# A change to a kernel

A Trainium2 kernel in Tile. Each change is traced through the code before it is run; then its result is given, and at the end why.

## The inputs

From the reference program:

~~~python
D_MODEL = 1024
BATCH = 1
SEQ = 512
DEPTH = 1
DEC_BATCH = 8
DEC_SEQ = 16
PAST_LEN = 512
CHUNK = 64
LEFT_CHUNKS = 8
ATTN_REACH = LEFT_CHUNKS * CHUNK
D_SSM = D_MODEL // 2
D_ATTN = D_MODEL // 2
HEAD_DIM = 64
N_HEADS = D_ATTN // HEAD_DIM
MAX_REL = 128
N_REL = 2 * MAX_REL + 1
SSM_GROUP = 16
N_GROUPS = D_SSM // SSM_GROUP
SSM_STATE = 64
DT_MIN = 0.001
DT_MAX = 0.1
D_FF = ((8 * D_MODEL // 3 + 255) // 256) * 256
CONV_W = 3
D_IN = D_SSM + 3 * D_ATTN + 2 * D_MODEL
RMS_EPS = 1e-6
MASK_VALUE = -1e30
kernel_name = 'hybrid_s5_chunk_attn_convglu_stream_step'
~~~

The reference program's inputs, by name, type and shape:

~~~text
x_prompt: float32 [1, 512, 1024]
x_sample: float32 [8, 16, 1024]
state_ssm_re: float32 [1, 8, 32, 64]
state_ssm_im: float32 [1, 8, 32, 64]
cache_attn_k: float32 [1, 8, 512, 8, 64]
cache_attn_v: float32 [1, 8, 512, 8, 64]
cache_conv: float32 [1, 8, 2, 2816]
g_mix: float32 [1, 1024]
w_in: float32 [1, 1024, 4096]
ssm_lambda_re: float32 [1, 32, 64]
ssm_lambda_im: float32 [1, 32, 64]
ssm_log_dt: float32 [1, 32]
ssm_b_re: float32 [1, 32, 64, 16]
ssm_b_im: float32 [1, 32, 64, 16]
ssm_c_re: float32 [1, 32, 16, 64]
ssm_c_im: float32 [1, 32, 16, 64]
ssm_d: float32 [1, 32, 16]
w_ssm_glu: float32 [1, 512, 2048]
attn_rel_bias: float32 [1, 8, 257]
w_attn_up: float32 [1, 512, 1024]
w_o: float32 [1, 1024, 1024]
g_ffn: float32 [1, 1024]
w_up: float32 [1, 1024, 5632]
conv_w: float32 [1, 3, 2816]
conv_b: float32 [1, 2816]
w_down: float32 [1, 2816, 1024]
g_final: float32 [1024]
~~~

## The kernel

This version passes the check below. Parts that the changes do not touch are left out, as marked.

~~~python
import numpy as np
import concourse.bass as bass
import concourse.bacc as bacc
import concourse.tile as tile
from concourse import mybir
from concourse.bass_utils import run_bass_kernel_spmd
from contextlib import ExitStack
F32 = mybir.dt.float32
F32R = mybir.dt.float32r
I32 = mybir.dt.int32
AF = mybir.ActivationFunctionType
OP = mybir.AluOpType
PSUM = bass.MemoryType.PSUM
DRAM = bass.MemoryType.DRAM
T, NS, TS = 640, 8, 16
HT = 320
D, DFF = 1024, 2816
KD, KF = 8, 22
NC_ = 80
NEG = -1e30
EPS = 1e-6
MAGIC = 12582912.0
PARTS = (8, 8, 6)
SEG_A = 384
U_U, U_V, U_K, U_Q, U_GS, U_GA = 0, 4, 8, 12, 16, 24
U_GLU, U_UP, U_O, U_F = 32, 40, 44, 52
N_UNITS = 118
C_GM, C_GF, C_GO, C_CW, C_CB = 0, 8, 16, 24, 90
N_VEC = 112
def body(nc, tc, d, ctx):
    E = ctx.enter_context
    const = E(tc.tile_pool(name="const", bufs=1))
    wp = E(tc.tile_pool(name="wp", bufs=2))
    heap = E(tc.tile_pool(name="heap", bufs=45))
    psb = E(tc.tile_pool(name="psb", bufs=2, space=PSUM))
    pss = E(tc.tile_pool(name="pss", bufs=1, space=PSUM))
    dram = E(tc.tile_pool(name="dram", bufs=1, space=DRAM))
    E(tc.manual_schedule())
    V, A, G, PE, S = nc.vector, nc.scalar, nc.gpsimd, nc.tensor, nc.sync
    uid = [0]
    def nm(s):
        uid[0] += 1
        return f"{s}{uid[0]}"
    def ht(dt=F32, w=T):
        return heap.tile([128, w], dt, tag="T", name=nm("h"))
    def bigps():
        return psb.tile([128, 2, 512], F32, tag="big", name=nm("pb"))
    def smps(tag):
        return pss.tile([128, 512], F32, tag=tag, name=nm(tag))
    def two(t):
        return t.rearrange("p (h t) -> p h t", h=2)
    def vcol(c):
        return vec[:, c:c + 1]
    ident = const.tile([128, 128], F32, name="ident")
    ones = const.tile([128, 128], F32, name="ones")
    vec = const.tile([128, N_VEC], F32, name="vec")
    hist = const.tile([128, KF, NS, 2], F32, name="hist")
    RS = const.tile([128, T], F32, name="RS")
    rst = const.tile([128, 8], F32, name="rst")
    eps = const.tile([128, 1], F32, name="eps")
    nc.scalar.dma_start(vec, d["vec"])
    G.memset(ones, 1.0)
    warm = smps("sX")
# ... lines 64 to 67 left out
    G.affine_select(out=ident, in_=ident, pattern=[[-1, 128]], compare_op=OP.not_equal, fill=1.0,
                    base=0, channel_multiplier=1)
    raws, pairs = {}, {}
    def load(u):
        if u < N_UNITS:
            raws[u] = wp.tile([128, 1024], F32, tag="wr", bufs=3, name=nm("wr"))
            S.dma_start(raws[u], d["w"][u])
    res_pool = [None]
    def split_hi(u):
        if u < N_UNITS:
            if res_pool[0] is not None and u < N_UNITS - 2:
                hi = res_pool[0].tile([128, 1024], F32R, tag="rh", name=nm("rh"))
                lo = res_pool[0].tile([128, 1024], F32R, tag="rl", name=nm("rl"))
            else:
                hi = wp.tile([128, 1024], F32R, tag="wh", name=nm("wh"))
                lo = wp.tile([128, 1024], F32R, tag="wl", name=nm("wl"))
            pairs[u] = (hi, lo)
            A.activation(hi, raws[u], AF.Copy)
    def split_lo(u):
        if u < N_UNITS:
            hi, lo = pairs[u]
            V.tensor_tensor(lo, raws[u], hi.bitcast(F32), op=OP.subtract)
    def mm(ps, lhs, rhs, start, stop):
        PE.matmul(ps, lhs, rhs, start=start, stop=stop)
    def mm3(ps, u, b, x, start, stop):
        hi, lo = (z[:, b * 128:b * 128 + 128] for z in pairs[u])
        xh, xl = x
        hs = (slice(0, HT), slice(HT, T))
        for h in range(2):
            mm(ps[:, h, :HT], hi, xh[:, hs[h]], start, False)
        for h in range(2):
            mm(ps[:, h, :HT], hi, xl[:, hs[h]], False, False)
        for h in range(2):
            mm(ps[:, h, :HT], lo, xh[:, hs[h]], False, stop)
    clock = [0]
    events = {}
    def later(n, fn):
        events.setdefault(clock[0] + n, []).append(fn)
    side = [None, 0.0, 1.0]
    def tick():
        while clock[0] in events:
            for fn in events.pop(clock[0]):
                fn()
        if side[0] is not None:
            side[1] += side[2]
            while side[1] >= 1.0 and side[0] is not None:
                side[1] -= 1.0
                if next(side[0], "end") == "end":
                    side[0] = None
        clock[0] += 1
    def slot(u, segs):
        later(0, lambda: load(u + 3))
        later(0, lambda: split_hi(u + 1))
        later(2, lambda: split_lo(u + 1))
        for s in segs:
            tick()
            s()
    def split_into(dst, src, scale, d_hi, d_lo):
        hi, lo = dst
        def f_hi():
            if scale is None:
                A.activation(hi, src, AF.Copy)
            else:
                A.activation(hi, src, AF.Copy, scale=scale)
        def f_lo():
            if scale is None:
                V.tensor_tensor(lo, src, hi.bitcast(F32), op=OP.subtract)
            else:
                V.scalar_tensor_tensor(lo, src, scale, hi.bitcast(F32), op0=OP.mult, op1=OP.subtract)
        later(d_hi, f_hi)
        later(d_lo, f_lo)
    def pair(pool=None):
        if pool is None:
            return (ht(F32R), ht(F32R))
        return tuple(pool.tile([128, T], F32R, tag="ce", name=nm("ce"), bufs=4) for _ in range(2))
    def stat_steps(pool, accs, out, col, n, tags):
        p1 = smps(tags[0])
        v = pool.tile([128, 5], F32, tag="sv", name=nm("sv"), bufs=2)
        psums = []
        r = pool.tile([128, 5], F32, tag="sr", name=nm("sr"), bufs=2)
        y = rst[:, col:col + n]
        def s0():
            for t in range(n):
                for i, a in enumerate(accs):
                    mm(p1[:, 2 * t:2 * t + 2], a[:, t * 128:t * 128 + 128], ones[:, 0:2], i == 0,
                       i == len(accs) - 1)
            A.activation(r[:, :n], p1[:, 0:2 * n:2], AF.Sqrt, scale=1.0 / D, bias=eps)
            V.tensor_scalar(v[:, :n], p1[:, 0:2 * n:2], -0.5 / D, -0.5 * EPS, op0=OP.mult, op1=OP.add)
        def s1():
            V.reciprocal(y, r[:, :n])
            V.tensor_tensor(r[:, :n], y, y, op=OP.mult)
            V.tensor_tensor(r[:, :n], r[:, :n], v[:, :n], op=OP.mult)
            V.scalar_tensor_tensor(y, r[:, :n], 1.5, y, op0=OP.add, op1=OP.mult)
        def s2():
            for i in range(0, n, 4):
                p2 = smps(tags[1 + i // 4])
                m = min(4, n - i)
                for t in range(m):
                    c = col + i + t
                    mm(p2[:, t * 128:t * 128 + 128], rst[:, c:c + 1].to_broadcast([128, 128]), ident,
                       True, True)
                if out is not None:
                    A.activation(out[:, i * 128:(i + m) * 128], p2[:, 0:m * 128], AF.Copy)
                psums.append(p2)
            return psums
        return s0, s1, s2
    usc = [dram.tile([128, 8 * NC_], F32, name=f"us{f}") for f in range(4)]
    ysc = [dram.tile([128, 8 * NC_], F32, name=f"ys{f}") for f in range(4)]
    Ut = []
    def shuffled(t):
        return (t.rearrange("(j h) (g c) -> j h g c", j=8, g=8).rearrange("j h g c -> (h g) j c"))
    def scan_order(t):
        p = t.rearrange("p (j c) -> p c j", j=8)
        s = t.rearrange("p (j c) -> p j c", j=8)[:, :, 0:16].rearrange("p j (i n) -> p n i j", i=2)
        return p[:, 16:80, :], s
    def cj(a):
        return a.rearrange("p (c j) -> p c j", j=8)
    def nij(a):
        return a.rearrange("p (n i j) -> p n i j", n=8, i=2)
    def u_evac(f, ps):
        ev = ht()
        pv, sv = scan_order(ev)
        V.tensor_tensor(pv[:, 0:40, :], cj(ps[:, 0, 0:320]), cj(RS[:, 0:320]), op=OP.mult)
        V.tensor_tensor(pv[:, 40:64, :], cj(ps[:, 1, 0:192]), cj(RS[:, 320:512]), op=OP.mult)
        V.tensor_tensor(sv, nij(ps[:, 1, 192:320]), nij(RS[:, 512:640]), op=OP.mult)
        G.dma_start(shuffled(usc[f]), ev.rearrange("p (j c) -> p j c", j=8))
        u = ht()
        G.dma_start(u, usc[f])
        Ut.append(u.rearrange("p (g c) -> p g c", g=8))
    def paced(ops, budget):
        acc = 0.0
        for cost, fn in ops:
            if acc and acc + cost > budget:
                yield
                acc = 0.0
            acc += cost
            fn()
        yield
    def s5():
        st = ExitStack()
        sp = st.enter_context(tc.tile_pool(name="ssm", bufs=1))
        ops = []
        def rec(cost, f, *a, **k):
            ops.append((cost, lambda: f(*a, **k)))
        def small(n=16, dt=F32):
            return sp.tile([128, n], dt, name=nm("sm"))
        lam = sp.tile([128, 3, 16], F32, name="lam")
        bm = sp.tile([128, 2, 16, 16], F32, name="bm")
        cm = sp.tile([128, 2, 16, 16], F32, name="cm")
        SV = sp.tile([128, 2, 16, 89], F32, name="SV")
        dd = ht(F32, 512)
        for t, n in ((lam, "lam"), (bm, "b"), (cm, "c"), (dd, "dd")):
            S.dma_start(t, d[n])
        S.dma_start(SV[:, :, :, 0:8], d["s0"])
        S.dma_start(hist, d["hist"])
        yield
        C0 = 0.11
        def mul(o, a, b, c=C0):
            rec(c, V.tensor_tensor, o, a, b, op=OP.mult)
        def add(o, a, b, c=C0):
            rec(c, V.tensor_tensor, o, a, b, op=OP.add)
        def sub(o, a, b, c=C0):
            rec(c, V.tensor_tensor, o, a, b, op=OP.subtract)
        def ts(o, i, s1, s2, op0, op1=None):
            if op1 is None:
                rec(C0, V.tensor_scalar, o, i, s1, None, op0=op0)
            else:
                rec(C0, V.tensor_scalar, o, i, s1, s2, op0=op0, op1=op1)
        def stt(o, a, s, b, op0, op1, c=C0):
            rec(c, V.scalar_tensor_tensor, o, a, s, b, op0=op0, op1=op1)
        def exp_(x):
# ... lines 239 to 292 left out
        PW = sp.tile([128, 2, 9, 16], F32, name="PW")
# ... lines 294 to 298 left out
        tq = sp.tile([128, 4, 16], F32, name="tq")
# ... lines 300 to 311 left out
        PR = sp.tile([128, 2, 16, 8], F32, name="PR")
        PF = sp.tile([128, 2, 16, 8], F32, name="PF")
        L4 = sp.tile([128, 4, 2, 2, 16], F32, name="L4")
        scr = [ht() for _ in range(2)]
        for c in range(2):
            rec(0, A.activation, PR[:, c].rearrange("p g j -> p j g"), PW[:, c, 7::-1, :], AF.Copy)
            rec(0, A.activation, PF[:, c].rearrange("p g j -> p j g"), PW[:, c, 1:9, :], AF.Copy)
        lr, li = PW[:, 0, 8, :], PW[:, 1, 8, :]
        sq2 = small()
        for l in range(4):
            if l:
# ... lines 323 to 334 left out
        Bc = sp.tile([128, 2, 16], F32, name="Bc")
# ... lines 336 to 343 left out
        add(Bc[:, 0, :], Bc[:, 0, :], t1)
        mul(Bc[:, 1, :], ai, lre)
        mul(t1, ar, lim)
        sub(Bc[:, 1, :], Bc[:, 1, :], t1)
        for c in range(2):
            mul(Bc[:, c, :], Bc[:, c, :], iv)
        def cmul(o_re, o_im, a, b, t, cost, neg_im=False):
            mul(t, a[1], b[1], cost)
            mul(o_re, a[0], b[0], cost)
            sub(o_re, o_re, t, cost)
            mul(t, a[0], b[1], cost)
            mul(o_im, a[1], b[0], cost)
            if neg_im:
                f = "p a b c -> p (a b c)"
                stt(o_im.rearrange(f), o_im.rearrange(f), -1.0, t.rearrange(f), OP.mult, OP.subtract, cost)
            else:
                add(o_im, o_im, t, cost)
        bb = sp.tile([128, 2, 16, 16], F32, name="bb")
        tb = sp.tile([128, 512], F32, tag="tb", name=nm("tb"), bufs=2)
        cmul(bb[:, 0], bb[:, 1], [bm[:, c] for c in range(2)],
             [Bc[:, c, :, None].to_broadcast([128, 16, 16]) for c in range(2)],
             tb[:, 0:256].rearrange("p (a b) -> p a b", a=16), 0.33)
        Cb = [ht(F32, 512).rearrange("p (g x) -> p g x", g=16) for c in range(2)]
        for c in range(2):
            rec(0, G.memset, Cb[c], 0.0)
            for g2 in range(2):
                s = slice(g2 * 64, g2 * 64 + 64)
                rec(0, A.activation, Cb[c][s, :, g2 * 16:g2 * 16 + 16], cm[s, c], AF.Copy, scale=(1.0, -1.0)[c])
        rec(C0, V.memset, SV[:, :, :, 16:17], 0.0)
        yield from paced(ops, 0.5)
        T0p = smps("sP")
        w1s, wts = {}, {}
        def w1_ops(q):
            del ops[:]
            w1 = sp.tile([128, 2, 4, 8, 16], F32, tag="w", name=nm("w1"), bufs=3)
            tb = sp.tile([128, 512], F32, tag="tb", name=nm("tb"), bufs=2)
            g4 = slice(4 * q, 4 * q + 4)
            cmul(w1[:, 0], w1[:, 1],
                 [PR[:, c, g4, :, None].to_broadcast([128, 4, 8, 16]) for c in range(2)],
                 [bb[:, c, g4, None, :].to_broadcast([128, 4, 8, 16]) for c in range(2)],
                 tb.rearrange("p (a b c) -> p a b c", a=4, b=8), 0.6)
            w1s[q] = w1.rearrange("p c g j h -> p c g (j h)")
            return list(ops)
        def tr(q, c):
            if c == 0:
                wts[q] = sp.tile([128, 2, 4, 128], F32, tag="wt", name=nm("wt"), bufs=2)
            ps = smps("sT")
            for g in range(4):
                PE.transpose(ps[:, g * 128:(g + 1) * 128], w1s[q][:, c, g, :], ident)
            A.activation(wts[q][:, c].rearrange("p g x -> p (g x)"), ps, AF.Copy)
        def resp(q):
            for c in range(2):
                for g in range(4):
                    PE.matmul(T0p[32 * g:32 * g + 32, q * 128:q * 128 + 128], Cb[c][:, 4 * q + g, :],
                              w1s[q][:, c, g, :], start=(c == 0), stop=(c == 1), tile_position=(0, 32 * g))
        def vin(q, gg):
            ps = smps("sS")
            pv = ps[:, 0:320].rearrange("p (g c s) -> p g c s", g=2, c=2)
# ... lines 402 to 410 left out
            A.activation(o[:, :, :, 81:89], pv[:, :, :, 8:16], AF.Copy)
        def thunks(*fs):
            return [(0.25, f) for f in fs]
        al = w1_ops(0) + w1_ops(1) + w1_ops(2) + w1_ops(3)
# ... lines 415 to 425 left out
        kts, w2s = {}, {}
        T0t = ht(F32, 512)
        def t0():
            ps = smps("sT")
            for q in range(4):
                PE.transpose(ps[:, q * 128:q * 128 + 128], T0t[:, q * 128:q * 128 + 128], ident)
            V.tensor_tensor(T0, ps, dd, op=OP.add)
        def shift(q):
            ks = sp.tile([128, 8, 8, 16], F32, tag="ks", name=nm("ks"), bufs=2)
            G.memset(ks, 0.0)
            for j in range(8):
                G.dma_start(ks[0:16 * (j + 1), j].rearrange("p g h -> p (g h)"),
                            T0[16 * (7 - j):128, q * 128:q * 128 + 128])
            kts[q] = ks
        def kt(q):
            k = sp.tile([128, 8, 8, 16], F32, tag="wt", name=nm("KT"), bufs=2)
            A.activation(k.rearrange("p g j h -> p j g h"), kts[q], AF.Copy)
            kts[q] = k.rearrange("p g j h -> p g (j h)")
        def w2_ops(q):
            del ops[:]
            w2 = sp.tile([128, 2, 4, 8, 16], F32, tag="w", name=nm("w2"), bufs=3)
            tb = sp.tile([128, 512], F32, tag="tb", name=nm("tb"), bufs=2)
            g4 = slice(4 * q, 4 * q + 4)
            cmul(w2[:, 0], w2[:, 1],
                 [PF[:, c, g4, :, None].to_broadcast([128, 4, 8, 16]) for c in range(2)],
                 [cm[:, c, g4, None, :].to_broadcast([128, 4, 8, 16]) for c in range(2)],
                 tb.rearrange("p (a b c) -> p a b c", a=4, b=8), 0.6, neg_im=True)
            w2s[q] = w2.rearrange("p c g j h -> p c g (j h)")
            return list(ops)
        A.activation(T0t, T0p, AF.Copy)
        yield
        yield
        t0()
        yield
        shift(0)
        shift(1)
        yield from paced(w2_ops(0), 0.7)
        def comb(dst, src, n, stride, lv):
            res = []
            if n > 16:
                return (comb(dst, src, 16, stride, lv)
                        + comb(dst + 16 * stride, src + 16 * stride, n - 16, stride, lv))
            o = SV[:, :, :, dst:dst + (n - 1) * stride + 1:stride]
            p = [t_[:, 0:32 * n].rearrange("p (y g n) -> p y g n", y=2, g=16) for t_ in (scr[0], scr[1])]
            for x in range(2):
                i = SV[:, x:x + 1, :, src:src + (n - 1) * stride + 1:stride].to_broadcast([128, 2, 16, n])
                l = L4[:, lv, x, :, :, None].to_broadcast([128, 2, 16, n])
                res.append((0.09 + n * 0.033, lambda x=x, i=i, l=l: V.tensor_tensor(p[x], i, l, op=OP.mult)))
            for x in range(2):
                res.append((0.19 + n * 0.033, lambda x=x: V.tensor_tensor(o, o, p[x], op=OP.add)))
            return res
# ... lines 477 to 487 left out
        seq += comb(81, 8, 8, 1, 0)
        w = w2_ops(1)
        yield from paced(seq, 0.6)
        yield from paced(w, 0.6)
        kt(0)
        G.dma_start(d["o_s"], SV[:, :, :, 80:89])
        yos = {}
        def yout(q, gg):
            if gg == 0:
                yos[q] = ht()
            ps = smps(("sS", "sX")[gg])
            for g in range(4):
                s = slice(gg * 64, gg * 64 + 64)
                o = ps[:, g * 80:(g + 1) * 80]
                mm(o, kts[q][:, 2 * g + gg, :], Ut[q][:, 2 * g + gg, :], True, False)
                for c in range(2):
                    mm(o, w2s[q][s, c, g, :], SV[s, c, 4 * q + g, 0:80], False, c == 1)
            A.activation(yos[q].rearrange("p (g a c) -> p g a c", g=4, a=2)[:, :, gg, :],
                         ps[:, 0:320].rearrange("p (g c) -> p g c", g=4), AF.Copy)
        for q in range(4):
            w = w2_ops(q + 2) if q < 2 else []
            post = thunks(lambda q=q: yout(q, 0), lambda q=q: yout(q, 1))
            if q < 2:
                post[1:1] = thunks(lambda q=q: shift(q + 2))
            if q < 3:
                post += thunks(lambda q=q: kt(q + 1))
            yield from paced([x for pr in zip(post, w) for x in pr] + w[len(post):] + post[len(w):], 0.7)
            G.dma_start(ysc[q], yos[q])
        st.close()
    vt_, qT, kT, yh, att = [], [], [], [], []
    def attention():
        st = ExitStack()
        ap_ = st.enter_context(tc.tile_pool(name="attn", bufs=2))
        att.extend(qT)
        plan = {}
        cnt = [0]
        def evac(o, i):
            cnt[0] += 1
            if cnt[0] % 2:
                A.activation(o, i, AF.Copy)
            else:
                V.tensor_copy(o, i)
        QB = ap_.tile([128, 4, NS, 2, TS], F32, name="QB", bufs=1)
        G.memset(QB, 0.0)
        for hp in range(4):
            for h2 in range(2):
                s = slice(64 * h2, 64 * h2 + 64)
                V.tensor_copy(QB[s, hp, :, h2, :], qT[hp][s, 512:640].rearrange("p (n i) -> p n i", n=8))
            yield
        def exps(sb, w, mx):
            V.tensor_scalar(mx[:, 2:3], mx[:, 1:2], -1.0, None, op0=OP.mult)
            e = ap_.tile([128, T], F32, tag="e", name=nm("e"), bufs=4)
            A.activation(e[:, :w], sb[:, :w], AF.Exp, bias=mx[:, 2:3], accum_out=mx[:, 3:4])
            return e
        def tiles():
            sb = ap_.tile([128, T], F32, tag="sb", name=nm("sb"))
            mx = ap_.tile([128, 8], F32, tag="mx", name=nm("mx"), bufs=6)
            return sb, mx
        def at(t, fn):
            plan.setdefault(t, []).append(fn)
        po = [None]
        pbs, kvs, sbs = {}, {}, {}
        def load_pb(h):
            if h < 8:
                pbs[h] = ap_.tile([128, 512], F32, tag="pb", name=nm("pb"))
                S.dma_start(pbs[h], d["pbias"][h])
        def prompt(t0, h, t):
            hp, h2 = h // 2, h % 2
            w = 128 * (t + 1)
            s = slice(64 * h2, 64 * h2 + 64)
            m = {}
            def a():
                sc = smps("sS")
                mm(sc[:, :w], qT[hp][s, 128 * t:128 * t + 128], kT[hp][s, 0:w], True, True)
                sb, mx = tiles()
                V.tensor_tensor_reduce(sb[:, :w], sc[:, :w], pbs[h][:, 512 - w:512], 1.0, -3.0e38,
                                       op0=OP.add, op1=OP.max, accum_out=mx[:, 1:2])
                m["e"], m["mx"] = exps(sb, w, mx), mx
            def n():
                e, mx = m["e"], m["mx"]
                V.reciprocal(mx[:, 4:5], mx[:, 3:4])
                V.tensor_scalar(e[:, :w], e[:, :w], mx[:, 4:5], None, op0=OP.mult)
            def b():
                e = m["e"]
                pt = smps("sT")
                for k in range(t + 1):
                    PE.transpose(pt[:, k * 128:k * 128 + 128], e[:, k * 128:k * 128 + 128], ident)
                m["eT"] = ap_.tile([128, 512], F32, tag="eT", name=nm("eT"), bufs=3)
                evac(m["eT"][:, :w], pt[:, :w])
            def c():
                if h2 == 0 and t == 0:
                    po[0] = smps("sP")
                for k in range(t + 1):
                    mm(po[0][s, 128 * t:128 * t + 128], vt_[k][:, h * 64:h * 64 + 64],
                       m["eT"][:, k * 128:k * 128 + 128], k == 0, k == t)
                if h2 == 1 and t == 3:
                    evac(att[hp][:, 0:512], po[0])
            at(t0, a)
            at(t0 + 4, n)
            at(t0 + 7, b)
            at(t0 + 11, c)
        def load_kv(hp, g4):
            if g4 == 0:
                sbs[hp] = ap_.tile([128, 576], F32, tag="sbias", name=nm("sbias"), bufs=1)
                S.dma_start(sbs[hp], d["sbias"][hp])
            kc, vc = [], []
            for i in range(2):
                k = ap_.tile([128, 2, 512], F32, tag="kc", name=nm("kc"), bufs=3)
                S.dma_start(k, d["kc"][hp, g4, :, 2 * i:2 * i + 2])
                kc.append(k)
            for i in range(2):
                v = ap_.tile([128, 2, 4, 128], F32, tag="vc", name=nm("vc"), bufs=4)
                S.dma_start(v, d["vc"][hp, g4, :, 2 * i:2 * i + 2])
                vc.append(v)
            kvs[hp, g4] = (kc, vc)
        def sample(t0, hp, g4):
            m = {}
            gs = slice(64 * g4, 64 * g4 + 64)
            cols = slice(512 + 64 * g4, 576 + 64 * g4)
            def a():
                kc = kvs[hp, g4][0]
                sc, sx = smps("sS"), smps("sX")
                for n in range(4):
                    PE.matmul(sc[32 * n:32 * n + 32, :], QB[:, hp, 4 * g4 + n].rearrange("p a b -> p (a b)"),
                              kc[n // 2][:, n % 2, :], start=True, stop=True, tile_position=(0, 32 * n))
                mm(sx[:, 0:64], QB[:, hp, 4 * g4:4 * g4 + 4].rearrange("p n a b -> p (n a b)"),
                   kT[hp][:, cols], True, True)
                sb, mx = tiles()
                V.tensor_tensor_reduce(sb[:, 0:512], sc, sbs[hp][:, 0:512], 1.0, -3.0e38,
                                       op0=OP.add, op1=OP.max, accum_out=mx[:, 0:1])
                V.tensor_tensor_reduce(sb[:, 512:576], sx[:, 0:64], sbs[hp][:, 512:576], 1.0, mx[:, 0:1],
                                       op0=OP.add, op1=OP.max, accum_out=mx[:, 1:2])
                m["e"], m["mx"], m["sx"] = exps(sb, 576, mx), mx, sx
            def b():
                e, sx = m["e"], m["sx"]
                V.reciprocal(m["mx"][:, 4:5], m["mx"][:, 3:4])
                pt = smps("sT")
                for k in range(4):
                    PE.transpose(pt[:, k * 128:k * 128 + 128], e[:, k * 128:k * 128 + 128], ident)
                PE.transpose(sx[0:64, 64:192], e[:, 512:576], ident)
                m["eT"] = ap_.tile([128, 512], F32, tag="eT", name=nm("eT"), bufs=3)
                evac(m["eT"], pt)
                m["eN"] = ap_.tile([128, 128], F32, tag="eN", name=nm("eN"))
                V.tensor_copy(m["eN"][gs, :], sx[0:64, 64:192])
            def c():
                vc = kvs[hp, g4][1]
                sx = m["sx"]
                for k in range(4):
                    for n in range(4):
                        PE.matmul(sx[32 * n:32 * n + 32, 192:320], m["eT"][:, k * 128 + 32 * n:k * 128 + 32 * n + 32],
                                  vc[n // 2][:, n % 2, k, :], start=(k == 0), stop=False, tile_position=(0, 32 * n))
                for n in range(4):
                    PE.matmul(sx[32 * n:32 * n + 32, 192:320], m["eN"][gs, 32 * n:32 * n + 32],
                              vt_[4][gs, hp * 128:hp * 128 + 128], start=False, stop=True,
                              tile_position=(64 * g4, 32 * n))
                m["on"] = ap_.tile([128, 128], F32, tag="on", name=nm("on"))
                V.tensor_scalar(m["on"], sx[:, 192:320], m["mx"][:, 4:5], None, op0=OP.mult)
            def e_():
                sx = m["sx"]
                PE.transpose(sx[:, 320:448], m["on"], ident)
                for h2 in range(2):
                    s = slice(64 * h2, 64 * h2 + 64)
                    evac(att[hp][s, cols].rearrange("p (n i) -> p n i", n=4),
                         sx[s, 320:448].rearrange("p (n a i) -> p n a i", n=4, a=2)[:, :, h2, :])
            at(t0, a)
            at(t0 + 7, b)
            at(t0 + 11, c)
            at(t0 + 14, e_)
        load_pb(0)
        load_pb(1)
        load_kv(0, 0)
        t0 = 0
        for h in range(8):
            for t in range(4):
                prompt(t0, h, t)
                t0 += 3
            at(t0 - 3 + 1, lambda h=h: load_pb(h + 2))
            sample(t0, h // 2, h % 2)
            if h < 7:
                at(t0 + 1, lambda h=h: load_kv((h + 1) // 2, (h + 1) % 2))
            t0 += 4
        ys = []
        def load_y():
            if len(ys) < 4:
                y = ap_.tile([128, T], F32, tag="sb", name=nm("y"))
                S.dma_start(y.rearrange("p (j c) -> p j c", j=8), shuffled(ysc[len(ys)]))
                ys.append(y)
        for t in range(t0 + 15):
            for fn in plan.get(t, []):
                fn()
# ... lines 678 to 681 left out
        for f in range(4):
            pv, sv = scan_order(ys[f])
            g = ap_.tile([128, T], F32, tag="e", name=nm("g"), bufs=4)
# ... lines 685 to 693 left out
    def side_work():
        yield from s5()
        side[2] = 172 / (249 - clock[0])
        yield from attention()
    xh = []
    xctx = ExitStack()
    xin = xctx.enter_context(tc.tile_pool(name="xin", bufs=1))
    accs = [xin.tile([128, T], F32, name=f"acc{i}") for i in range(2)]
    A.activation(rst, ones[:, 0:8], AF.Sqrt)
    xs = [xin.tile([128, T], F32, name=f"x{k}") for k in range(KD)]
    for u in range(2):
        raws[u] = wp.tile([128, 1024], F32, tag="wr", bufs=3, name=nm("wr"))
    c0, c1, c2 = slice(0, 128), slice(128, 512), slice(512, 1024)
    def load_cols(u, c):
        S.dma_start(raws[u][:, c], d["w"][u, :, c])
# ... lines 709 to 721 left out
    for u in range(2):
        pairs[u] = (wp.tile([128, 1024], F32R, tag="wh", name=nm("wh")),
                    wp.tile([128, 1024], F32R, tag="wl", name=nm("wl")))
    def split_cols(u, c):
        A.activation(pairs[u][0][:, c], raws[u][:, c], AF.Copy)
        V.tensor_tensor(pairs[u][1][:, c], raws[u][:, c], pairs[u][0][:, c].bitcast(F32), op=OP.subtract)
    def split_x(k, parts=(slice(0, T),)):
        g = vcol(C_GM + k)
        h, l = pair()
        for s in parts:
            A.activation(h[:, s], xs[k][:, s], AF.Copy, scale=g)
            V.scalar_tensor_tensor(l[:, s], xs[k][:, s], g, h[:, s].bitcast(F32), op0=OP.mult, op1=OP.subtract)
        xh.append((h, l))
    def square(k):
        q = xin.tile([128, T], F32, tag="q" + "ap"[k % 2], name=nm("q"), bufs=2)
        A.activation(q if k > 1 else accs[k], xs[k], AF.Square)
        if k > 1:
            V.tensor_tensor(accs[k % 2], accs[k % 2], q, op=OP.add)
    def square_h(pool, acc, src, first):
        if first:
            A.activation(acc, src, AF.Square)
        else:
            q = pool.tile([128, T], F32, tag="q", name=nm("q"), bufs=2)
            A.activation(q, src, AF.Square)
            V.tensor_tensor(acc, acc, q, op=OP.add)
# ... lines 747 to 781 left out
    later(0, lambda: u_evac(1, ps01[1]))
    def proj(u, acts, evac):
        ps = bigps()
        slot(u, [lambda k=k: mm3(ps, u, k, acts[k], k == 0, k == KD - 1) for k in range(KD)])
        later(0, lambda: evac(ps))
# ... lines 787 to 789 left out
    def v_units():
        vt_.extend(ht(F32, 512) for _ in range(5))
        b0, b1 = bigps(), bigps()
        banks = [b0[:, 0], b0[:, 1], b1[:, 0], b1[:, 1], smps("sX")]
# ... lines 794 to 801 left out
                def ev():
                    for t_ in ((0, 1), (2, 3), (4,))[t // 2]:
                        A.activation(vt_[t_], banks[t_], AF.Copy, scale=rst[:, t_:t_ + 1])
                        G.dma_start(d["o_v"][t_], vt_[t_])
                later(0, ev)
        for j in range(4):
            slot(U_V + j, [lambda t=t, i=i: seg(j, t, i) for t in range(5) for i in range(2)])
    def qk_evac(f, ps, dst, scale):
        o = ht()
        if scale is None:
            V.tensor_tensor(two(o), ps[:, :, :HT], two(RS), op=OP.mult)
            G.dma_start(d["o_k"][f], o)
        else:
            V.scalar_tensor_tensor(two(o), ps[:, :, :HT], scale, two(RS), op0=OP.mult, op1=OP.mult)
        dst.append(o)
# ... lines 817 to 822 left out
    def gate_evac(ps):
        o = ht()
        V.tensor_tensor(two(o), ps[:, :, :HT], two(RS), op=OP.mult)
        gates.append(o)
# ... lines 827 to 835 left out
    mp = mctx.enter_context(tc.tile_pool(name="mix", bufs=2))
    def sigmoid(t):
        A.activation(t, t, AF.Sigmoid)
    def glu(i):
        pa, pb = bigps(), bigps()
        def ev_b():
            s = mp.tile([128, T], F32, tag="sB", name=nm("sB"))
            A.activation(two(s), pb[:, :, :HT], AF.Sigmoid)
            later(2, lambda: V.tensor_tensor(gates[i], gates[i], s, op=OP.mult))
        def seg(k):
            if k < 4:
                mm3(pa, U_GLU + i, k, yh[k], k == 0, k == 3)
            else:
                mm3(pb, U_GLU + i, k, yh[k - 4], k == 4, k == 7)
# ... lines 850 to 866 left out
        def ev(j):
            i = 2 * u + j
            m = gates[8 + i]
            V.tensor_tensor(two(m), pp[j][:, :, :HT], two(m), op=OP.mult)
            V.tensor_tensor(m, m, gates[i], op=OP.add)
            p = pair()
            split_into(p, m, None, 1, 2)
            mixh.append(p)
# ... lines 875 to 881 left out
    acc2 = mp.tile([128, T], F32, name="acc2", bufs=1)
    xr = {}
    def load_x(i):
        if i < 8:
            xr[i] = mp.tile([128, T], F32, tag="xr", name=nm("xr"))
            S.dma_start(xr[i], d["x"][i])
# ... lines 888 to 903 left out
    def o_proj(i):
        ps = bigps()
        slot(U_O + i, [lambda k=k: mm3(ps, U_O + i, k, mixh[k], k == 0, k == 7) for k in range(8)])
        later(0, lambda: o_evac(i, ps))
# ... lines 908 to 912 left out
    NA = 2 + 512 + NS * 18
    L = NA - 2
    def c_sample(c):
        return bass.AP(tensor=c.tensor, offset=c.offset + 514, ap=[c.ap[0], [18, NS], [1, TS]])
    state = {}
    def a_evac(f, ps):
        a = fp[0].tile([128, NA], F32, tag="a", name=nm("a"))
# ... lines 920 to 926 left out
        c = fp[0].tile([128, L], F32, tag="c", name=nm("c"))
        def conv(j):
            if j == 0:
                G.tensor_copy(oc[0][:, f, 0:2], a[:, 512:514])
                G.tensor_copy(oc[0][:, f, 2:18].rearrange("p (n s) -> p n s", n=NS), asm[:, :, 16:18])
                V.tensor_scalar(c, a[:, 0:L], vcol(C_CW + 3 * f), vcol(C_CB + f), op0=OP.mult, op1=OP.add)
            else:
                V.scalar_tensor_tensor(c, a[:, j:L + j], vcol(C_CW + 3 * f + j), c, op0=OP.mult, op1=OP.add)
        def gelu():
            g = fp[0].tile([128, T], F32, tag="g", name=nm("g"))
            A.activation(g[:, 0:512], c[:, 0:512], AF.Gelu_apprx_tanh)
            A.activation(g[:, 512:640].rearrange("p (n i) -> p n i", n=NS), c_sample(c), AF.Gelu_apprx_tanh)
            state[f] = g
# ... lines 940 to 942 left out
    def b_evac(f, ps, dst):
        g = state[f]
        b = fp[0].tile([128, T], F32, tag="b", name=nm("b"))
        V.tensor_tensor(two(b), ps[:, :, :HT], two(RS), op=OP.mult)
        def prod():
            V.tensor_tensor(g, g, b, op=OP.mult)
        later(1, prod)
        split_into(dst, g, None, 2, 3)
    u = U_F
    f0 = 0
    for part, nf in enumerate(PARTS):
        cs = []
        for j in range(nf):
            f = f0 + j
            if fp[0] is None:
                def open_fp():
                    mctx.close()
                    fp[0] = fctx.enter_context(tc.tile_pool(name="ffn", bufs=2))
                    oc[0] = fp[0].tile([128, KF, 18], F32, name="oc", bufs=1)
# ... lines 962 to 965 left out
            if part == 2 and j == nf - 1:
                res_pool[0] = fctx.enter_context(tc.tile_pool(name="res", bufs=4))
# ... lines 968 to 970 left out
        if part < 2:
            def down(i, u, cs):
                ps = bigps()
                slot(u, [lambda k=k: mm3(ps, u, k, cs[k], k == 0, k == 7) for k in range(8)])
                later(0, lambda: V.tensor_tensor(two(h_[i]), ps[:, :, :HT], two(h_[i]), op=OP.add))
# ... lines 976 to 985 left out
        V.tensor_tensor(hs, ps, hs, op=OP.add)
        def sq():
            if i == 0:
                A.activation(accs[sg][:, 0:b - a], hs, AF.Square)
            elif i == 7:
                A.activation(last[sg][:, 0:b - a], hs, AF.Square)
            else:
                q = fin_tmp()
                A.activation(q[:, 0:b - a], hs, AF.Square)
                V.tensor_tensor(accs[sg][:, 0:b - a], accs[sg][:, 0:b - a], q[:, 0:b - a], op=OP.add)
        (later if sg == 0 else now)(1, sq)
    def now(n, fn):
        fn()
    qs = []
    def fin_tmp():
        qs.append(ht())
        return qs[-1]
    def fin_out(sg, i, rs):
        a, b = segs[sg]
        o = ht()
        V.scalar_tensor_tensor(o[:, 0:b - a], h_[i][:, a:b], vcol(C_GO + i), rs, op0=OP.mult, op1=OP.mult)
        (S if i % 2 == 0 or sg == 0 else nc.scalar).dma_start(d["o_y"][i, :, a:b], o[:, 0:b - a])
# ... lines 1008 to 1015 left out
        hi, lo = (z[:, (b % 8) * 128:(b % 8) * 128 + 128] for z in pairs[u + b // 8])
# ... lines 1017 to 1049 left out
def _blocks(w):
    k, f = w.shape
    return w.reshape(k // 128, 128, f // 128, 128).transpose(2, 0, 1, 3)
def _units(blocks):
    n = blocks.shape[0] // 8
    return blocks.reshape(n, 8, 128, 128).transpose(0, 2, 1, 3).reshape(n, 128, 1024)
def layout(i):
# ... lines 1057 to 1087 left out
    def gp(a):
        return a.reshape(16, 2, 64).transpose(1, 2, 0).reshape(128, 16)
    ldt = np.broadcast_to(i["ssm_log_dt"][0][:, None], (32, 64))
    o["lam"] = c(np.stack([gp(i["ssm_lambda_re"][0]), gp(i["ssm_lambda_im"][0]), gp(ldt)], 1))
    def gph(a):
        return a.reshape(16, 2, 64, 16).transpose(1, 2, 0, 3).reshape(128, 16, 16)
    o["b"] = c(np.stack([gph(i["ssm_b_re"][0]), gph(i["ssm_b_im"][0])], 1))
    o["c"] = c(np.stack([gph(i["ssm_c_re"][0].transpose(0, 2, 1)), gph(i["ssm_c_im"][0].transpose(0, 2, 1))], 1))
    dd = np.zeros((8, 16, 32, 16), np.float32)
    ar = np.arange(16)
    dd[7, ar, :, ar] = i["ssm_d"][0].T
    o["dd"] = dd.reshape(128, 512)
    def st(a):
        return a.reshape(8, 16, 2, 64).transpose(2, 3, 1, 0).reshape(128, 16, 8)
# ... lines 1102 to 1109 left out
    sb = np.full((4, 4, 2, 16, 576), np.float32(NEG), np.float32)
# ... lines 1111 to 1119 left out
OUTS = {"o_y": (8, 128, T), "o_k": (4, 128, T), "o_v": (5, 128, 512), "o_s": (128, 2, 16, 9), "o_c": (128, KF, 18)}
def build(arrays):
    nc = bacc.Bacc("TRN2", target_bir_lowering=False, num_devices=1)
    d = {}
    for name, a in arrays.items():
        d[name] = nc.dram_tensor("in_" + name, a.shape, mybir.dt.from_np(a.dtype), kind="ExternalInput").ap()
    for name, s in OUTS.items():
        d[name] = nc.dram_tensor(name, s, F32, kind="ExternalOutput").ap()
    with tile.TileContext(nc) as tc, ExitStack() as ctx:
        body(nc, tc, d, ctx)
    return nc
# ... lines 1131 to 1136 left out
    def c(a, *shape):
        return np.ascontiguousarray(a.reshape(shape))
# ... lines 1139 to 1145 left out
def kernel(**inputs):
    a = layout({k: np.asarray(v) for k, v in inputs.items()})
    nc = build(a)
    r = run_bass_kernel_spmd(nc, [{"in_" + k: v for k, v in a.items()}], core_ids=[0])
    return unpack(r.results[0])
~~~

## The check

Each version is built for the chip and then run in the instruction-level simulator with its race detector on. The run must end, and the outputs must be finite and agree with the reference within bounds. A version can fail by a data race, a semaphore race, a deadlock, NaN or inf, wrong values, a read of memory that it has not written, or a refusal by the build. The simulator fills memory that was never written with NaN and refuses most reads of bytes that still belong to an earlier tile. Tile gives a tile its slot at its first write; tiles of one tag take their slots in the order in which the code first writes them, while other ready work may be reordered; a deadlock over slots is found when the kernel is built.

## Change 1, to the kernel above

~~~diff
--- before.py
+++ after.py
@@ -31,7 +31,7 @@
     E = ctx.enter_context
     const = E(tc.tile_pool(name="const", bufs=1))
     wp = E(tc.tile_pool(name="wp", bufs=2))
-    heap = E(tc.tile_pool(name="heap", bufs=45))
+    heap = E(tc.tile_pool(name="heap", bufs=37))
     psb = E(tc.tile_pool(name="psb", bufs=2, space=PSUM))
     pss = E(tc.tile_pool(name="pss", bufs=1, space=PSUM))
     dram = E(tc.tile_pool(name="dram", bufs=1, space=DRAM))
@@ -216,7 +216,8 @@
         cm = sp.tile([128, 2, 16, 16], F32, name="cm")
         SV = sp.tile([128, 2, 16, 89], F32, name="SV")
         dd = ht(F32, 512)
-        for t, n in ((lam, "lam"), (bm, "b"), (cm, "c"), (dd, "dd")):
+        cs = sp.tile([128, 2, 32, 16], F32, name="cs")
+        for t, n in ((lam, "lam"), (bm, "b"), (cm, "c"), (dd, "dd"), (cs, "cs")):
             S.dma_start(t, d[n])
         S.dma_start(SV[:, :, :, 0:8], d["s0"])
         S.dma_start(hist, d["hist"])
@@ -316,6 +317,7 @@
         for c in range(2):
             rec(0, A.activation, PR[:, c].rearrange("p g j -> p j g"), PW[:, c, 7::-1, :], AF.Copy)
             rec(0, A.activation, PF[:, c].rearrange("p g j -> p j g"), PW[:, c, 1:9, :], AF.Copy)
+        PB = sp.tile([128, 2, 4, 2, 4, 8], F32, name="PB")
         lr, li = PW[:, 0, 8, :], PW[:, 1, 8, :]
         sq2 = small()
         for l in range(4):
@@ -347,17 +349,13 @@
         sub(Bc[:, 1, :], Bc[:, 1, :], t1)
         for c in range(2):
             mul(Bc[:, c, :], Bc[:, c, :], iv)
-        def cmul(o_re, o_im, a, b, t, cost, neg_im=False):
+        def cmul(o_re, o_im, a, b, t, cost):
             mul(t, a[1], b[1], cost)
             mul(o_re, a[0], b[0], cost)
             sub(o_re, o_re, t, cost)
             mul(t, a[0], b[1], cost)
             mul(o_im, a[1], b[0], cost)
-            if neg_im:
-                f = "p a b c -> p (a b c)"
-                stt(o_im.rearrange(f), o_im.rearrange(f), -1.0, t.rearrange(f), OP.mult, OP.subtract, cost)
-            else:
-                add(o_im, o_im, t, cost)
+            add(o_im, o_im, t, cost)
         bb = sp.tile([128, 2, 16, 16], F32, name="bb")
         tb = sp.tile([128, 512], F32, tag="tb", name=nm("tb"), bufs=2)
         cmul(bb[:, 0], bb[:, 1], [bm[:, c] for c in range(2)],
@@ -371,6 +369,10 @@
                 rec(0, A.activation, Cb[c][s, :, g2 * 16:g2 * 16 + 16], cm[s, c], AF.Copy, scale=(1.0, -1.0)[c])
         rec(C0, V.memset, SV[:, :, :, 16:17], 0.0)
         yield from paced(ops, 0.5)
+        for g2 in range(2):
+            for hf in range(2):
+                S.dma_start(PB[hf * 64:hf * 64 + 64, :, :, g2].rearrange("p c q g j -> p (c q) (g j)"),
+                            PF[g2 * 64:g2 * 64 + 64].rearrange("p c (q g) j -> p (c q) (g j)", q=4))
         T0p = smps("sP")
         w1s, wts = {}, {}
         def w1_ops(q):
@@ -443,15 +445,28 @@
             kts[q] = k.rearrange("p g j h -> p g (j h)")
         def w2_ops(q):
             del ops[:]
-            w2 = sp.tile([128, 2, 4, 8, 16], F32, tag="w", name=nm("w2"), bufs=3)
-            tb = sp.tile([128, 512], F32, tag="tb", name=nm("tb"), bufs=2)
-            g4 = slice(4 * q, 4 * q + 4)
-            cmul(w2[:, 0], w2[:, 1],
-                 [PF[:, c, g4, :, None].to_broadcast([128, 4, 8, 16]) for c in range(2)],
-                 [cm[:, c, g4, None, :].to_broadcast([128, 4, 8, 16]) for c in range(2)],
-                 tb.rearrange("p (a b c) -> p a b c", a=4, b=8), 0.6, neg_im=True)
-            w2s[q] = w2.rearrange("p c g j h -> p c g (j h)")
+            w2 = sp.tile([128, 8, 8, 16], F32, tag="w", name=nm("w2"), bufs=3)
+            for g2 in range(2):
+                tb = sp.tile([128, 512], F32, tag="tb", name=nm("tb"), bufs=2)
+                tv = tb.rearrange("p (a b c) -> p a b c", a=4, b=8)
+                a = [PB[:, c, q, g2, :, :, None].to_broadcast([128, 4, 8, 16]) for c in range(2)]
+                g4 = slice(8 * q + 4 * g2, 8 * q + 4 * g2 + 4)
+                b = [cs[:, c, g4, None, :].to_broadcast([128, 4, 8, 16]) for c in range(2)]
+                o = w2[:, 4 * g2:4 * g2 + 4]
+                mul(tv, a[1], b[1], 0.6)
+                mul(o, a[0], b[0], 0.6)
+                sub(o, o, tv, 0.6)
+            w2s[q] = w2.rearrange("p g j h -> p g (j h)")
             return list(ops)
+        sws = {}
+        def stack(q):
+            t = ht()
+            v = t.rearrange("p (a g s) -> p a g s", a=2, g=4)
+            for g2 in range(2):
+                for c in range(2):
+                    S.dma_start(v[c * 64:c * 64 + 64, g2], SV[g2 * 64:g2 * 64 + 64, c, 4 * q:4 * q + 4, 0:80])
+            sws[q] = v
+        A.activation(PB[64:128, 0], PB[64:128, 0], AF.Copy, scale=-1.0)
         A.activation(T0t, T0p, AF.Copy)
         yield
         yield
@@ -488,6 +503,8 @@
         seq += comb(81, 8, 8, 1, 0)
         w = w2_ops(1)
         yield from paced(seq, 0.6)
+        stack(0)
+        stack(1)
         yield from paced(w, 0.6)
         kt(0)
         G.dma_start(d["o_s"], SV[:, :, :, 80:89])
@@ -497,18 +514,16 @@
                 yos[q] = ht()
             ps = smps(("sS", "sX")[gg])
             for g in range(4):
-                s = slice(gg * 64, gg * 64 + 64)
                 o = ps[:, g * 80:(g + 1) * 80]
                 mm(o, kts[q][:, 2 * g + gg, :], Ut[q][:, 2 * g + gg, :], True, False)
-                for c in range(2):
-                    mm(o, w2s[q][s, c, g, :], SV[s, c, 4 * q + g, 0:80], False, c == 1)
+                mm(o, w2s[q][:, 4 * gg + g, :], sws[q][:, gg, g, :], False, True)
             A.activation(yos[q].rearrange("p (g a c) -> p g a c", g=4, a=2)[:, :, gg, :],
                          ps[:, 0:320].rearrange("p (g c) -> p g c", g=4), AF.Copy)
         for q in range(4):
             w = w2_ops(q + 2) if q < 2 else []
             post = thunks(lambda q=q: yout(q, 0), lambda q=q: yout(q, 1))
             if q < 2:
-                post[1:1] = thunks(lambda q=q: shift(q + 2))
+                post[1:1] = thunks(lambda q=q: (shift(q + 2), stack(q + 2)))
             if q < 3:
                 post += thunks(lambda q=q: kt(q + 1))
             yield from paced([x for pr in zip(post, w) for x in pr] + w[len(post):] + post[len(w):], 0.7)
@@ -551,10 +566,12 @@
             if h < 8:
                 pbs[h] = ap_.tile([128, 512], F32, tag="pb", name=nm("pb"))
                 S.dma_start(pbs[h], d["pbias"][h])
+        def half(h2):
+            return slice(64 * h2, 64 * h2 + 64)
         def prompt(t0, h, t):
             hp, h2 = h // 2, h % 2
             w = 128 * (t + 1)
-            s = slice(64 * h2, 64 * h2 + 64)
+            s = half(h2)
             m = {}
             def a():
                 sc = smps("sS")
@@ -574,18 +591,22 @@
                     PE.transpose(pt[:, k * 128:k * 128 + 128], e[:, k * 128:k * 128 + 128], ident)
                 m["eT"] = ap_.tile([128, 512], F32, tag="eT", name=nm("eT"), bufs=3)
                 evac(m["eT"][:, :w], pt[:, :w])
-            def c():
-                if h2 == 0 and t == 0:
-                    po[0] = smps("sP")
-                for k in range(t + 1):
-                    mm(po[0][s, 128 * t:128 * t + 128], vt_[k][:, h * 64:h * 64 + 64],
-                       m["eT"][:, k * 128:k * 128 + 128], k == 0, k == t)
-                if h2 == 1 and t == 3:
-                    evac(att[hp][:, 0:512], po[0])
             at(t0, a)
             at(t0 + 4, n)
             at(t0 + 7, b)
-            at(t0 + 11, c)
+            return m
+        def prompt_pv(t0, hp, t, ms):
+            def c():
+                if t == 0:
+                    po[0] = smps("sP")
+                for k in range(t + 1):
+                    for h2, m in enumerate(ms):
+                        h = 2 * hp + h2
+                        mm(po[0][half(h2), 128 * t:128 * t + 128], vt_[k][:, h * 64:h * 64 + 64],
+                           m["eT"][:, k * 128:k * 128 + 128], k == 0, k == t)
+                if t == 3:
+                    evac(att[hp][:, 0:512], po[0])
+            at(t0, c)
         def load_kv(hp, g4):
             if g4 == 0:
                 sbs[hp] = ap_.tile([128, 576], F32, tag="sbias", name=nm("sbias"), bufs=1)
@@ -657,15 +678,21 @@
         load_pb(1)
         load_kv(0, 0)
         t0 = 0
-        for h in range(8):
+        for hp in range(4):
             for t in range(4):
-                prompt(t0, h, t)
-                t0 += 3
-            at(t0 - 3 + 1, lambda h=h: load_pb(h + 2))
-            sample(t0, h // 2, h % 2)
-            if h < 7:
-                at(t0 + 1, lambda h=h: load_kv((h + 1) // 2, (h + 1) % 2))
-            t0 += 4
+                ms = []
+                for h2 in range(2):
+                    ms.append(prompt(t0, 2 * hp + h2, t))
+                    if t == 3:
+                        at(t0 + 1, lambda h=2 * hp + h2: load_pb(h + 2))
+                    t0 += 3
+                prompt_pv(t0 - 3 + 11, hp, t, ms)
+                if t % 2:
+                    i = 2 * hp + t // 2
+                    sample(t0, hp, t // 2)
+                    if i < 7:
+                        at(t0 + 1, lambda i=i: load_kv((i + 1) // 2, (i + 1) % 2))
+                    t0 += 4
         ys = []
         def load_y():
             if len(ys) < 4:
@@ -1093,6 +1120,9 @@
         return a.reshape(16, 2, 64, 16).transpose(1, 2, 0, 3).reshape(128, 16, 16)
     o["b"] = c(np.stack([gph(i["ssm_b_re"][0]), gph(i["ssm_b_im"][0])], 1))
     o["c"] = c(np.stack([gph(i["ssm_c_re"][0].transpose(0, 2, 1)), gph(i["ssm_c_im"][0].transpose(0, 2, 1))], 1))
+    cp = [i["ssm_c_" + n][0].transpose(0, 2, 1).reshape(4, 4, 2, 64, 16).transpose(3, 0, 2, 1, 4)
+          for n in ("re", "im")]
+    o["cs"] = c(np.stack([np.stack(cp), np.stack(cp[::-1])], 2).reshape(128, 2, 32, 16))
     dd = np.zeros((8, 16, 32, 16), np.float32)
     ar = np.arange(16)
     dd[7, ar, :, ar] = i["ssm_d"][0].T
~~~

### Trace

**Step 1. The hunks in order.**
- `heap` goes from `bufs=45` to `bufs=37`. A slot holds 640 fp32, or 2560 bytes, so 20480 bytes per partition are released.
- `cs` [128,2,32,16] is new in `ssm` (4096 bytes), loaded on the sync queue.
- `PB` [128,2,4,2,4,8] is new (2048 bytes).
- `cmul` loses `neg_im`.
- Four DMAs fill `PB` from `PF`.
- `w2_ops` builds one [128,8,8,16] tile on tag "w", with two "tb" tiles.
- `stack` takes one heap tile per q and copies `SV` into it. One activation negates `PB[64:128, 0]`.
- `yout` uses one K=128 matmul for the state part. `stack` calls are added.
- In `attention`, the PV matmuls move to `prompt_pv`, and the loop goes hp, t, h2.
- The host builds `cs`.

**Step 2. Is the stacked algebra right?**
The old weights were `PFre*cre - PFim*cim` against S_re and `-(PFim*cre) - PFre*cim` against S_im. On the host, `np.stack([np.stack(cp), np.stack(cp[::-1])], 2)` gives [half, 64, variant, ...]. Partitions 0-63 hold (re, im) and 64-127 hold (im, re). The new tile computes `a0*b0 - a1*b1`. The lower half gives PFre*cre - PFim*cim. On the upper half a0 is -PFre after the activation, giving -PFre*cim - PFim*cre. Both match.

The group index is 8q+2g+g2 in `reshape(4, 4, 2, 64, 16)` and 2(4q+g)+g2 in `gph`. The transpose stores q, g2, g, so `8 * q + 4 * g2` addresses it. `w2s[q][:, 4 * gg + g, :]` and `sws[q][:, gg, g, :]` agree.

**Step 3. Are the new operands legal, and written first?**
The `PB` destination has c stride 256 and q stride 64, so (c q) merges. The `PF` source has strides 128 and 32, which merge too. Both sides are [64, 8, 32]. `PF` is filled by ops drained by `yield from paced(ops, 0.5)` before these DMAs. The negation has four free dims, contiguous; `G.memset(QB, 0.0)` already gives an engine four free dims. `stack` fills 2*4*80 = 640 columns, all of them, from `SV` after `paced(seq, 0.6)`. No partition moves outside dim 0. Tile orders these reads behind the writes.

**Step 4. Tags "w" and "tb".**
Three "w" slots hold w2 of 0, 1 and 2. w2(3) is first written during q=1, after `yout(0, 1)`. Each "tb" is consumed by its `sub` before the one two later. This closes.

**Step 5. Does eT with 3 slots still suffice?**
For hp=0, `b` runs at 7, 10, 13, 16, then 19 for the sample, then 23, 26, 29, 32 and 35. PV runs at 14, 20, 30 and 36; sample `c` runs at 23 and 39. Live tiles: three at 13, two at 16 (after 14 frees two), three at 19, one left at 20, three at 29, three at 35. The next hp writes at 39, 42 and 45 before PV at 46, which is three again. Three slots are enough. `e` keeps its old spacing.

**Step 6. PSUM in `prompt_pv`, and the other loads.**
The two heads' groups are interleaved, but on partitions 0-63 and 64-127. The Trainium skill's PSUM page says groups in different quadrants of one bank are independent, so neither start clears the other's bits. `po[0]` is taken at 14, evacuated at 36 and retaken at 46.

`load_pb(2)` at 23 follows the read at 22, and `load_pb(3)` at 26 follows the read at 25. `load_kv` keeps its order, with i = 2hp + t//2. The last PV is at 96+36 = 132, inside 143. `att[hp]` overwrites `qT[hp]` at 36, after the score reads at 22 and 25. No fault here.

**Step 7. Do 37 heap slots hold everything live at once?**
The printed heap allocations include:
- `split_x` calls `pair()` without a pool: 2 x 8 = 16 tiles. `proj` reads all eight pairs for every unit, gates included, until the last gate unit 31.
- `vt_`: 5 tiles. All are read by attention through hp=3.
- `qk_evac`: `o = ht()`, 4 q and 4 k. The q tiles become `att` and live on past the gates.
- `gate_evac`: `o = ht()`, appended to `gates`; 16 over units 16..31, all read later by `glu` and the mix.

When unit 30 is evacuated, 15 gates + 16 xh + 4 att = 35 are live. `yh` must also exist by the first `glu` unit. Its makers are partly left out, but `mm3` wants pairs, and `pair()` draws on the heap: 8 more gives 43. That sits just under 45 and well over 37.

**Step 8. Does it depend on the unseen `yh` lines?**
Pacing is `172 / (249 - clock[0])`, a rate at which 172 steps would end near clock 249. Units 2..31 take 26*8 + 4*10 = 248 ticks, which suggests the same end point. The plan's 143 steps plus 4 for QB are 147 of the 172, so the plan ends some ticks sooner. So at the last hp about 13 gates exist. Then 16 xh + 4 att + 5 vt + 1 kT + 13 gates = 39, already above 37, without `yh`.

**Step 9. Earlier, near the end of s5.**
Attention needs q, whose last unit ends near clock 120. Live then: 16 xh, 5 vt, 4 k, 4 q = 29. If the S5 output loop overlaps, `Ut` up to 4, `sws` 2 to 3 and `yos` 1 or 2 bring it to 36-38. The new `stack` tiles raise this peak while the pool shrinks. The exact overlap is not visible.

**Step 10. Would a short pool only delay work?**
A gate evacuation on the vector engine waits for a heap slot. The xh tiles are freed only by unit 31's matmuls, which need the two "big" PSUM slots that the blocked evacuations must drain. The vt and kT tiles are freed by attention, whose vector instructions stand behind the blocked one in a FIFO queue. Nothing can release a slot, so this is a cycle.

**Step 11. Space.**
The `ssm` pool grows by 6144 bytes and the heap shrinks by 20480. No overflow arises from the change.

**Step 12. Weighing.**
The algebra, DMAs, PSUM groups and attention rotation all close. The heap count does not: at least about 39, and most likely 43, tiles must be live against 37 slots, with the releases behind the waiting writes. The forecast is a slot deadlock found at the build. The remaining doubt is where left-out lines place `yh` and the exact pacing.

Verdict before the run: it deadlocks (chance of passing: 9 in 100).

### Result

The version deadlocked.

~~~text
DeadlockException: Deadlock detected!
Tile h534_3331 (needed by I-3332, InstTensorTensor from kernel.py::852) is waiting for a slot of tag 'T' of pool 'heap' (bufs=37); all of that tag's slots are held by h10_146, h13_169, h14_170, h15_187, h167_1331, h16_188, h172_1404, h177_1481, h182_1546, h187_1611, h18_209, h194_1686, h19_210, h207_1781, h219_1870, h21_227, h228_1959, h22_228, h24_246, h255_2107, h25_247, h27_253, h28_254, h290_2239, h30_260, h31_261, h335_2436, h372_2608, h417_2797, h453_2972, h493_3146, h85_555, h86_556, h87_557, h88_558, h89_559, h9_145.
Tile sX541_3354 (needed by I-3359, InstMatmult from kernel.py::91) is waiting for a slot of tag 'sX' of pool 'pss' (bufs=1); all of that tag's slots are held by sX498_3154.
Tile wr574_3507 (needed by I-3508, InstDMACopy from kernel.py::74) is waiting for a slot of tag 'wr' of pool 'wp' (bufs=3); all of that tag's slots are held by wr454_2974, wr494_3148, wr535_3333.
If the tiles on a line above must be live at the same time, raise bufs= for their tag or give some of them another tag.
  line 1178, in kernel: nc = build(a)
  line 1158, in build: with tile.TileContext(nc) as tc, ExitStack() as ctx:
~~~

## Trying a fix

Steps 7, 8 and 10 found this: all 37 slots of tag 'T' in `heap` are held when `h534_3331` is needed, so the scheduler is stuck. The `sX` and `wr` lines are the waits beside it. A repair must supply the 43 tiles of step 7, within the SBUF space left.

~~~diff
--- before.py
+++ after.py
@@ -32,5 +32,5 @@
     const = E(tc.tile_pool(name="const", bufs=1))
     wp = E(tc.tile_pool(name="wp", bufs=2))
-    heap = E(tc.tile_pool(name="heap", bufs=37))
+    heap = E(tc.tile_pool(name="heap", bufs=44))
     psb = E(tc.tile_pool(name="psb", bufs=2, space=PSUM))
     pss = E(tc.tile_pool(name="pss", bufs=1, space=PSUM))
~~~

With 44 slots the 43 counted tiles fit: 16 `xh`, 15 gates, 4 `att` and likely 8 for `yh`, with one spare. The heap grows by 17920 bytes over the failing version and stays 2560 below the passing one, while `ssm` holds 6144 more. The printed `ssm` tiles leave a few KiB at most, and left-out small tiles may overflow that. A left-out heap tile is the lesser risk. Chance of passing: 72 in 100.

The patched version passed the check.

The run confirms that 44 slots clear the deadlock and that the SBUF space suffices; nothing was run on a chip. The patch cures the fault. It gives up seven of the eight slots that the change released, 17920 of 20480 bytes, and keeps the stacked state weights and the new attention order. "A repair must supply the 43 tiles" is not shown: that count guesses at the left-out `yh` lines.

## Why change 1 failed

The deciding rule is the message's: a first write waits while every slot of its tag is held, and no holder can leave before that write goes through. `xh`, `vt_`, k, `att` and gates must live together, and the work that would free them stands behind the blocked evacuation. Before the change, `bufs=45` on `heap` protected these lines. More slots are a real cure.

On a chip. The build stops while the instructions are being ordered, so no program exists and nothing reaches a chip.

The trace in hindsight. The forecast was right. Steps 7, 8 and 10 decided it: heap demand above 37, with the releases queued behind the blocked evacuation.
Step 7's "8 more gives 43", repeated in step 12 as "most likely 43, tiles must be live", is not a need that the runs establish. It rests on unseen `yh` lines, and `pair(pool)` need not use the heap. The patched version has 44 slots, so its pass does not test that count.
Step 8 looked for the overflow at "the last hp" with "about 13 gates" and one kT tile. The holder list fits this closely: the stop likely comes at the twelfth gate, where demand was 38. The thirteenth would make the step's 39.
Step 9's feared s5 overlap of "36-38" was apparently survived: the holder list is likely filled without s5 tiles.

To carry over. When a change lowers `bufs` of a shared tag, add up the tiles alive together at each stage of the interleaved work, here `xh`, `vt_`, k, q and gates. Then, under `tc.manual_schedule()` as here, check whether any release sits behind the waiting first write on the same engine's queue, or depends on work that does, as the matmuls that free `xh` do here.
